# A change to a kernel

A Trainium2 kernel in raw Bass. Each change is traced through the code before it is run; then its result is given, and at the end why.

## The inputs

From the reference program:

~~~python
D_MODEL = 1024
BATCH = 1
SEQ = 512
DEPTH = 1
GRID_W = 64
CTX_LEN = 256
D_MIX = D_MODEL
HEAD_DIM = 64
RW_W = D_MIX // 4
RW_H = RW_W // HEAD_DIM
RW_DH = HEAD_DIM
RW_LW = 64
RW_LA = 64
RW_LG = 128
NA_W = D_MIX // 2
NA_H = NA_W // HEAD_DIM
NA_KR = 8
NA_KC = 16
SC_W = D_MIX - RW_W - NA_W
SC_K = 3
PEER_H = 8
PEER_NKEYS = 128
PEER_N = PEER_NKEYS * PEER_NKEYS
PEER_DQ = 256
PEER_TOPK = 16
PEER_CHUNK = 128
NORM_EPS = 1e-6
GN_EPS = 64e-5
NEG_INF = -1e30
IN_SPLITS = (RW_W, RW_W, RW_W, 2 * RW_LW, 2 * RW_LA, RW_LG, NA_W, NA_W, NA_W, SC_W, SC_W, SC_W)
D_IN = sum(IN_SPLITS)
DEPTH_2 = 2
MEM_LEN = 256
ROPE_THETA = 10000.0
BLOCK = 128
SWA_HEADS = 8
SWA_KV_HEADS = 2
SWA_WINDOW = 128
MLA_HEADS = 8
MLA_Q_RANK = 384
MLA_KV_RANK = 256
MLA_NOPE_DIM = 64
MLA_ROPE_DIM = 32
MLA_V_DIM = 64
A_Q = SWA_HEADS * HEAD_DIM
A_KV = SWA_KV_HEADS * HEAD_DIM
EVEN_IN = A_Q + 2 * A_KV + MLA_Q_RANK + MLA_KV_RANK + MLA_ROPE_DIM
DIL_HEADS = D_MODEL // HEAD_DIM
X_HEADS = 4
def setup_inputs(seed=0):
    out = dict(first_inputs(seed))
    for name, value in second_inputs(seed + 1).items():
        if name != "x":
            out[name + "_2"] = value
    return out
def setup_inputs(seed=0):
    import zlib
    import numpy as np
    out = dict(_drawn_inputs(seed))
    spreads = {}
    factors = {'norm1_g': 6.08,
     'norm2_g': 8.0,
     'rw_w_up': 8.0,
     'rw_a0': 8.0,
     'rw_a_up': 2.726,
     'rw_k_k': 8.0,
     'rw_k_a': 8.0,
     'rw_lnx_g': 8.0,
     'na_rpb': 8.0,
     'l0_mix_norm_2': 8.0,
     'l0_sinks_2': 8.0,
     'l0_q_norm_2': 8.0,
     'l0_kv_norm_2': 8.0,
     'l0_x_norm_2': 8.0,
     'l0_mem_norm_2': 8.0,
     'l0_ffn_norm_2': 6.38,
     'l1_mix_norm_2': 8.0,
     'l1_x_norm_2': 8.0,
     'l1_mem_norm_2': 8.0,
     'l1_ffn_norm_2': 19.692,
     'final_norm_2': 7.886}
    for name, (base, spread) in spreads.items():
        noise = np.random.default_rng([zlib.crc32(name.encode()), seed]).standard_normal(out[name].shape)
        drawn = base * np.exp(spread * noise) if base else spread * noise
        out[name] = jnp.asarray(drawn.astype(out[name].dtype))
    for name, factor in factors.items():
        out[name] = (out[name] * factor).astype(out[name].dtype)
    return out
~~~

## The kernel

This version passes the check below. Parts that the changes do not touch are left out, as marked.

~~~python
from contextlib import ExitStack
import numpy as np
import concourse.bass as bass
from concourse import mybir
F32 = mybir.dt.float32
U32 = mybir.dt.uint32
I32 = mybir.dt.int32
ACT = mybir.ActivationFunctionType
ALU = mybir.AluOpType
AX = mybir.AxisListType.X
P = 128
D = 1024
DC = D // P
T = 512
TT = T // P
TC = 256
TK = T + TC
# ... lines 18 to 22 left out
    def __init__(self, sem, step=1):
        self.sem, self.step, self.value, self.at = sem, step, 0, {}
    def up(self, key):
        self.value += self.step
        assert self.at.setdefault(key, self.value) == self.value, key
        return self.sem, self.step
# ... lines 29 to 35 left out
        self.met, self.latest, self.over, self.steps, self.turn = {}, None, {}, 0, 0
    def wait_ge(self, signal, key):
        if not self.counting:
            v = signal.at[key]
            if self.met.get(signal, 0) < v:
                self.met[signal] = v
                self.e.wait_ge(signal.sem, v)
    def up(self, signal, key=None):
        self.steps += 1
        self.latest = signal, (self.steps if key is None else key)
        return signal.up(self.latest[1])
# ... lines 47 to 49 left out
    def claim(self, place, signal, key):
        if place in self.over:
            self.wait_ge(*self.over[place])
        self.over[place] = signal, key
# ... lines 54 to 74 left out
    for _ in steps or ():
        pass
def constants():
# ... lines 78 to 125 left out
    restart = np.ones((P, 780)); restart[:, ::65] = 0.0
    c["restart"] = restart
# ... lines 128 to 138 left out
    def landed(self, name):
        return self.get("landed_" + name, 16)
# ... lines 141 to 148 left out
def memory(k, A, PS):
    C = k.C
    k.bank = [PS[:, 512 * b:512 * b + 512] for b in range(8)]
# ... lines 152 to 161 left out
    k.XT, k.HT, k.OT = A.take(DC, T), A.take(DC, T), A.take(DC, T)
# ... lines 163 to 167 left out
    k.HC = A.take(DC, TC)
# ... lines 169 to 185 left out
    k.sq_ctx = flat(k.rows_ctx).rearrange("p (a b) -> p a b", b=TC)
    k.rstd_ctx = A.take(TC)
# ... lines 188 to 196 left out
    a.S = [A.take(width) for _ in range(2)]
# ... lines 198 to 218 left out
def column_places(k):
    k.rows_of, k.cg, r = [], {}, 0
    for name, src, n in column_sources(k.I):
        if r // P != (r + n - 1) // P:
            r = P
        k.rows_of.append((k.ROWS[r % P:r % P + n, r // P, :], src.rearrange("(c p) -> c p", p=P)))
# ... lines 225 to 238 left out
    S, na = k.S, k.na
# ... lines 240 to 245 left out
def prelude_sp(k, p):
    S, I, na = k.S, k.I, k.na
# ... lines 248 to 253 left out
    for n, (dst, src) in enumerate(k.rows_of):
        p.e.dma_start(dst, src).then_inc(*p.up(S.landed("rows"), n))
# ... lines 256 to 276 left out
def prelude_pe(k, p):
    S = k.S
# ... lines 279 to 282 left out
    turned_pe(k, p, "ctx", k.rows_ctx, TC // P)
# ... lines 284 to 288 left out
    for j, (tag, sq, n) in enumerate((("lat", k.sq_x, T), ("ctx", k.sq_ctx, TC))):
# ... lines 290 to 315 left out
def prelude_act(k, p):
    S = k.S
    for tag, dst, n in (("x", k.XT, T), ("ctx", k.HC, TC)):
        for c in range(0, DC, 2):
            p.wait_ge(S.transposes_filled, (tag, c))
            p.e.activation(dst[:, c, :], k.bank[c][:, 0:n], ACT.Copy).then_inc(*p.up(S.act_transposed, (tag, c)))
    p.wait_ge(S.columns_ready, 1)
    for j, name in enumerate(("c", "c_ctx")):
        p.e.activation(k.cvec[:, :, j], k.cg[name], ACT.Silu).then_inc(*p.up(S.silu_ready, j))
    for tag, src, sq, over in (("lat", k.XT, k.sq_x, "x"), ("ctx", k.HC, k.sq_ctx, "ctx")):
# ... lines 326 to 328 left out
        for c in range(DC):
            p.e.activation(sq[:, c, :], src[:, c, :], ACT.Square).then_inc(*p.up(S.squared, (tag, c)))
    p.wait_ge(S.landed("constants"), "rot96")
    for j, (tag, r, n) in enumerate((("lat", k.rstd, T), ("ctx", k.rstd_ctx, TC))):
        p.wait_ge(S.norm_filled, tag)
        p.e.activation(r, k.bank[2 + j][:, 0:n], ACT.Sqrt, scale=1.0 / D, bias=k.EPS).then_inc(*p.up(S.norm_root, tag))
    for g in range(ADA):
        p.wait_ge(S.ada_filled, g)
        p.e.activation(k.ada_out[0:2, T * g:T * g + T], k.bank[4 + g % 2][0:2, :], ACT.Copy).then_inc(*p.up(S.ada_rows, g))
    p.wait_ge(S.gains_ready, 1)
    for j, (tag, x) in enumerate((("lat", k.HT), ("ctx", k.HC))):
# ... lines 340 to 343 left out
def prelude_dve(k, p):
    S, na = k.S, k.na
    p.e.memset(k.ROWS, 0.0).then_inc(*p.up(S.rows_zeroed, 0))
    for tag, dst, n in (("x", k.XT, T), ("ctx", k.HC, TC)):
# ... lines 348 to 353 left out
    for tag, src, dst, r in (("lat", k.XT, k.HT, k.rstd), ("ctx", k.HC, k.HC, k.rstd_ctx)):
# ... lines 355 to 357 left out
        for c in range(DC):
            p.e.tensor_tensor(dst[:, c, :], src[:, c, :], r, ALU.mult).then_inc(*p.up(S.normed, (tag, c)))
# ... lines 360 to 367 left out
    for j, (tag, x) in enumerate((("lat", k.HT), ("ctx", k.HC))):
# ... lines 369 to 373 left out
    S, na = k.S, k.na
# ... lines 375 to 380 left out
    S = k.S
# ... lines 382 to 396 left out
    S = k.S
# ... lines 398 to 404 left out
    S = k.S
# ... lines 406 to 411 left out
def matmuls(k, p, b, m, n, slot, c_n, rhs, key):
    for c in range(c_n):
        ins = p.e.matmul(k.bank[b][0:m, 0:n], k.W[slot][:, c, 0:m], rhs(c), start=c == 0, stop=c == c_n - 1,
                         skip_group_check=True)
    ins.then_inc(*p.up(k.S.proj_filled, key))
def load_w(k, p, slot, pieces, key):
    p.claim(("w", slot), k.S.proj_filled, key)
    for j, (c0, w, n, src) in enumerate(pieces):
        p.e.dma_start(k.W[slot][:, 0:n, c0:c0 + w], src).then_inc(
            *p.up(k.S.landed(f"w{slot}"), key if j == len(pieces) - 1 else (key, j)))
class Work:
    def __init__(self, steps):
        self.steps, self.has_qk = steps, steps is None
    def advance(self, n):
        for _ in range(n):
            if self.steps is not None and next(self.steps, None) == "qk":
                self.has_qk = True
# ... lines 429 to 435 stand in the diff
    ended = []
    for u in range(n):
        waiting, ended = ended, []
        if u + 1 < n:
# ... lines 440 to 446 stand in the diff
            if a.ends_tile(u - 1):
                ended.append(u - 1)
        for x in waiting:
            yield "store", x
    yield "rest", 0
    for x in ended:
        yield "store", x
    yield "output", n - 1
    yield "store", n - 1
# ... lines 456 to 458 left out
    return None if j < 0 else (a.name, j // n, j % n)
def attention_sp(k, p, a):
    for i in range(a.n):
        a.prep_sp(k, p, a, i)
def attention_pe(k, p, a):
    S = k.S
# ... lines 465 to 473 stand in the diff
                continue
            if step == "rest":
                run(work.steps)
                continue
            if step == "next":
                work.to_qk()
                continue
            if step == "values":
                a.values_pe(k, p, a, i)
                continue
            tile, c0, w, qa, ka, va, bias, sink = units[u]
            m, nb = ka.shape[1], 0 if bias is None else bias.shape[1]
            if step == "scores":
# ... lines 487 to 494 left out
                for j, b in enumerate(group):
# ... lines 496 to 519 left out
                p.wait_ge(S.output_scaled, key)
                p.claim(("bank", a.store), (S.act_stored, S.dve_stored)[tile % 2], key)
                p.e.transpose(k.bank[a.store][:, 0:P], a.O[tile], k.ident).then_inc(*p.up(S.store_filled, key))
    barrier(k, p, a.name + ">")
def attention_act(k, p, a):
    S = k.S
# ... lines 526 to 534 stand in the diff
                continue
            if step == "rest":
                run(work.steps)
                continue
            if step == "next":
                work.to_qk()
                continue
            if step == "values":
                a.values_act(k, p, a, i)
                continue
# ... lines 545 to 563 left out
            elif step == "weights" and u % 2 == 0:
# ... lines 565 to 569 left out
                p.e.activation(a.PT[0][:, 0:m], k.PS[:, group[0] * 512:group[0] * 512 + m],
                               ACT.Copy).then_inc(*p.up(S.act_weights, key))
            elif step == "store" and tile % 2 == 0:
                p.wait_ge(S.store_filled, key)
                p.e.activation(a.dst(i, tile), k.bank[a.store][:, 0:P], ACT.Copy).then_inc(*p.up(S.act_stored, key))
    barrier(k, p, a.name + ">")
def attention_dve(k, p, a):
    S = k.S
    run(a.prep_dve(k, p, a, 0))
    a.finish_dve(k, p, a, 0)
    barrier(k, p, a.name + "<")
# ... lines 581 to 587 stand in the diff
                continue
            if step == "rest":
                run(work.steps)
                continue
            if step == "next":
                work.to_qk()
# ... lines 594 to 596 left out
                continue
            if step == "values":
                continue
# ... lines 600 to 652 left out
def attend(a, name, n, banks, rate, first, dst):
    a.name, a.n, a.rate = name, n, rate
# ... lines 655 to 661 left out
def product(k, p, b, m, n, slot, c_n, rhs, key):
    for c in range(c_n):
        ins = p.e.matmul(k.bank[b][0:m, 0:n], k.W[slot][:, c, 0:m], rhs(c), start=c == 0, stop=c == c_n - 1,
                         skip_group_check=True)
        if c == c_n - 1:
            ins.then_inc(*p.up(k.S.proj_filled, key))
        if c % 2 or c == c_n - 1:
            yield
def pauses(c_n):
    for _ in range((c_n + 1) // 2):
        yield
# ... lines 673 to 677 left out
def tokens_act(k, p, b, v_t, blocks, key):
    p.wait_ge(k.S.values_filled, key)
    p.e.activation(v_t, k.bank[b][:, 0:blocks * P].rearrange("p (k n) -> p k n", n=P),
                   ACT.Copy).then_inc(*p.up(k.S.values_ready, key))
def rotary_act(k, p, m, raw, b, scale, key, former=None, n=T):
# ... lines 683 to 685 left out
    p.e.activation(raw[0:m, :], k.bank[b][0:m, 0:n], ACT.Copy,
# ... lines 687 to 699 left out
def na_bias_pe(k, p, i):
    S, na = k.S, k.na
    p.wait_ge(S.landed(f"bias{i}"), (2 * i + 1, 1))
    for h in (2 * i, 2 * i + 1):
        for j, (c0, m) in enumerate(NA_PARTS):
# ... lines 705 to 708 left out
def na_bias_dve(k, p, i):
    S, na = k.S, k.na
    for h in (2 * i, 2 * i + 1):
        for j, (c0, m) in enumerate(NA_PARTS):
# ... lines 713 to 721 left out
def na_prep_sp(k, p, a, i):
    for j, col in enumerate(NA_COLUMNS):
# ... lines 724 to 729 left out
def na_prep_pe(k, p, a, i):
    S = k.S
    for j in range(3):
        p.wait_ge(S.landed(f"w{j}"), ("na", i))
        for part, (src, n) in enumerate(((k.HT, T), (k.HC, TC))[:2 if j else 1]):
# ... lines 735 to 739 left out
            p.claim(("bank", 7), (S.act_emptied, S.dve_emptied)[j % 2], key)
            yield from product(k, p, 7, P, n, j, DC, lambda c: src[:, c, :], key)
        if j == 1:
            yield from na_bias_pe(k, p, i)
            yield "qk"
def na_prep_act(k, p, a, i):
    S = k.S
    for j, dst in enumerate((a.q_n, a.k_n, a.v_f)):
        for part, (c0, n) in enumerate(((0, T), (T, TC))[:2 if j else 1]):
            key = "na", i, j, part
            yield from pauses(DC)
            if j % 2 == 0:
# ... lines 752 to 756 left out
                p.e.activation(dst[:, c0:c0 + n], k.bank[7][:, 0:n], ACT.Copy,
                               **(dict(scale=-0.125) if j == 0 else {})).then_inc(*p.up(S.act_emptied, key))
        if j == 1:
            for _ in range(4):
                yield
            yield "qk"
def na_prep_dve(k, p, a, i):
    S = k.S
    for j in range(3):
        for part, (c0, n) in enumerate(((0, T), (T, TC))[:2 if j else 1]):
            key = "na", i, j, part
            yield from pauses(DC)
# ... lines 769 to 772 left out
        if j == 1:
            yield from na_bias_dve(k, p, i)
            yield "qk"
def na_finish_dve(k, p, a, i):
    S = k.S
    p.wait_ge(S.act_emptied, ("na", i, 0, 0))
# ... lines 779 to 781 left out
def na_values_pe(k, p, a, i):
    p.wait_ge(k.S.act_emptied, ("na", i, 2, 1))
# ... lines 784 to 790 left out
def na_setup(k):
# ... lines 792 to 798 left out
    a.prep_sp, a.prep_pe, a.prep_act, a.prep_dve = na_prep_sp, na_prep_pe, na_prep_act, na_prep_dve
    a.finish_dve, a.values_pe, a.values_act = na_finish_dve, na_values_pe, na_values_act
def conv_dve(k, p):
    S, rw = k.S, k.rw
    u = rw.u
    p.e.memset(u, 0.0).then_inc(*p.up(S.vector_step))
    for g in range(2):
        o, w = k.OT[:, 6 + g, :], [k.cg["conv", j][:, g:g + 1] for j in range(3)]
        p.wait_ge(S.act_emptied, ("z_lat", 13 + g))
        p.in_order()
        p.e.tensor_tensor(u[:, 1:T + 1], rw.ZC[:, 2 + g, :], rw.ZC[:, 4 + g, :], ALU.mult).then_inc(*p.up(S.vector_step))
        p.in_order()
        p.e.tensor_scalar(o, u[:, 0:T], w[0], None, ALU.mult).then_inc(*p.up(S.vector_step))
        for j in (1, 2):
            p.in_order()
            p.e.scalar_tensor_tensor(out=o, in0=u[:, j:T + j], scalar=w[j], in1=o, op0=ALU.mult,
# ... lines 815 to 848 stand in the diff
C0 = float(np.exp(-0.5))
class Chunk:
    def __init__(self, A, B, ring, blocks_first):
        self.E1, self.KR = B.take(2, 2, 65), B.take(4, 2, 64)
        if blocks_first:
            self.diagonal_blocks(A)
# ... lines 855 to 869 left out
def rwkv_memory(k, rw, A):
    rw.V = rw.Z[:, 4:6, :]
    rw.mk = {name: A.take(w) for name, w in MASKS}
    rw.g_up, rw.omka = A.take(256), A.take(2)
    rw.Ls, rw.Bd, rw.Kd = A.take(2, 2, 65 * NCH), A.take(2, 2, TK), A.take(2, 2, TK)
    lat, ctx = flat(k.HT), flat(k.HC)
# ... lines 876 to 884 left out
    rw.gate = rw.Z[:, 6:8, TC:TK]
# ... lines 886 to 896 left out
    rw.w_up, rw.a_up, rw.u = over.take(256), over.take(256), over.take(T + 2)
    over.at = rw.sets[1].at
    rw.ZC, rw.restart, rw.lw = over.take(6, T), over.take(65 * NCH), over.take(2, 65 * NCH)
# ... lines 900 to 904 left out
def rwkv_load_sp(k, p):
    S, rw, I = k.S, k.rw, k.I
    for name in COMPUTE:
        p.wait_ge(S.get("ended_stage_" + name, 1), "na>")
    p.e.dma_start(rw.w_up, I["rw_w_up"][0].rearrange("d r c -> (d r) c")).then_inc(*p.up(S.landed("recurrence"), "w_up"))
    p.e.dma_start(rw.a_up, I["rw_a_up"][0].rearrange("d r c -> (d r) c")).then_inc(*p.up(S.landed("recurrence"), "a_up"))
    p.e.dma_start(rw.restart, k.C["restart"]).then_inc(*p.up(S.landed("recurrence"), "restart"))
    for name, w in MASKS:
        p.e.dma_start(rw.mk[name], k.C[name]).then_inc(*p.up(S.landed("recurrence"), name))
    p.e.dma_start(rw.g_up, I["rw_g_up"][0]).then_inc(*p.up(S.landed("recurrence"), "g_up"))
def rwkv_inputs_pe(k, p):
    S, rw = k.S, k.rw
    for _ in range(3):
        yield
    for g in range(2):
        p.wait_ge(S.keys_squared, g)
        for b, (c0, w) in enumerate(HALVES):
            p.claim(("bank", 3 + 2 * g + b), S.keys_root, g)
            ins = p.e.matmul(k.bank[3 + 2 * g + b][:, 0:w], k.headones, rw.sq[:, g, c0:c0 + w], start=True, stop=True,
                             skip_group_check=True)
        ins.then_inc(*p.up(S.keys_filled, g))
    yield
    yield
    p.wait_ge(S.landed("recurrence"), "a_up")
    p.wait_ge(S.tanh_ready, 0)
    for d in range(2):
        h = slice(64 * d, 64 * d + 64)
        for g in range(2):
            for x, up, src, done in ((3, rw.w_up, rw.Z[:, 6, :], S.decay_sigmoid), (5, rw.a_up, rw.Z[:, 7, :], S.rate_sigmoid)):
                for j, (c0, w) in enumerate(HALVES):
                    p.claim(("bank", x + j), done, (d, g))
                    ins = p.e.matmul(k.bank[x + j][:, 0:w], up[h, g * P:g * P + P], src[h, c0:c0 + w], start=True, stop=True,
                                     skip_group_check=True)
# ... lines 938 to 941 left out
    p.wait_ge(S.landed("recurrence"), "g_up")
    p.wait_ge(S.gate_sigmoid, 0)
    for g in range(2):
        p.claim(("bank", 3 + g), S.head_gated, g)
        p.e.matmul(k.bank[3 + g], rw.g_up[:, g * P:g * P + P], rw.Z[:, 8, TC:TK], start=True, stop=True,
# ... lines 947 to 956 left out
def rwkv_inputs_act(k, p):
    S, rw, cg = k.S, k.rw, k.cg
# ... lines 959 to 965 left out
    p.wait_ge(S.act_emptied, ("z_lat", 6))
# ... lines 967 to 991 left out
    p.wait_ge(S.act_emptied, ("z_lat", 8))
    p.e.activation(rw.Z[:, 8, TC:TK], rw.Z[:, 8, TC:TK], ACT.Sigmoid).then_inc(*p.up(S.gate_sigmoid, 0))
    yield
    yield
    for g in range(2):
        p.wait_ge(S.head_filled, ("gate", g))
        p.e.activation(rw.gate[:, g, :], k.bank[3 + g], ACT.Copy).then_inc(*p.up(S.head_gated, g))
def rwkv_inputs_dve(k, p):
    S, rw, cg = k.S, k.rw, k.cg
# ... lines 1001 to 1004 left out
    for g in range(2):
        p.wait_ge(S.act_emptied, ("z_lat", 2 + g))
        p.e.tensor_scalar(rw.KKn[:, g, :], Z[:, 2 + g, :], cg["rw_k_k"][:, g:g + 1], None,
                          ALU.mult).then_inc(*p.up(S.keys_gained, g))
    for g in range(2):
        p.wait_ge(S.keys_root, g)
        p.e.reciprocal(rw.sq[:, g, :], rw.sq[:, g, :]).then_inc(*p.up(S.vector_step))
        p.in_order()
        p.e.tensor_tensor(rw.KKn[:, g, :], rw.KKn[:, g, :], rw.sq[:, g, :], ALU.mult).then_inc(*p.up(S.keys_normed, g))
    p.wait_ge(S.landed("recurrence"), "restart")
    for d in range(2):
        for g in range(2):
            ls = rw.Ls[:, d, g, :]
            p.wait_ge(S.rate_sigmoid, (d, g))
            p.e.tensor_tensor_scan(ls, rw.restart, rw.lw[:, g, :], 0.0, ALU.mult, ALU.add).then_inc(*p.up(S.vector_step))
            p.in_order()
            p.e.tensor_tensor(rw.Bd[:, d, g, :], rw.KKn[:, g, :], rw.sq[:, 0, :], ALU.mult).then_inc(*p.up(S.vector_step))
            p.wait_ge(S.rate_mixed, (d, g))
            p.e.tensor_tensor(rw.Kd[:, d, g, :], Z[:, 2 + g, :], rw.sq[:, 1, :], ALU.mult).then_inc(
# ... lines 1024 to 1031 left out
def bonus_dve(k, p):
    S, rw = k.S, k.rw
    for g in range(2):
        p.wait_ge(S.act_emptied, ("z_lat", g))
        p.in_order()
        p.e.scalar_tensor_tensor(out=rw.ZC[:, g, :], in0=rw.Z[:, g, TC:TK], scalar=k.cg["rw_r_k"][:, g:g + 1],
                                 in1=rw.Z[:, 2 + g, TC:TK], op0=ALU.mult, op1=ALU.mult).then_inc(*p.up(S.bonus_product, g))
    for g in range(2):
        p.wait_ge(S.act_emptied, ("z_lat", 5))
        p.wait_ge(S.head_filled, ("bonus", g))
        p.e.tensor_tensor(rw.bonus[:, g, :], k.bank[6 + g], rw.V[:, g, TC:TK], ALU.mult).then_inc(*p.up(S.bonus_ready, g))
# ... lines 1043 to 1045 left out
    S, rw = k.S, k.rw
# ... lines 1047 to 1055 left out
def rwkv_begin(k, p):
    S = k.S
# ... lines 1058 to 1060 left out
    if p.name == "dve":
        p.wait_ge(S.landed("recurrence"), "g_up")
    if p.name == "pool":
        p.wait_ge(S.landed("recurrence"), "g_up")
        p.wait_ge(S.decay_ready, 1)
        p.wait_ge(S.act_emptied, ("z_lat", 5))
# ... lines 1067 to 1097 left out
def chunk_pe(k, p, c):
    S, rw = k.S, k.rw
# ... lines 1100 to 1104 left out
    for step, (name, left, right, w) in enumerate((
# ... lines 1106 to 1108 left out
        bank = chunk_bank(k, B, c, step)
# ... lines 1110 to 1114 left out
    def turned(step, name, src, signal):
        bank = chunk_bank(k, B, c, step)
        p.claim(chunk_place(B, c, step), signal, (c, name))
        for s in range(4):
            ins = p.e.transpose(bank[:, s * P:s * P + P], src[:, s, :], k.ident)
        ins.then_inc(*p.up(S.chunk_filled, (c, name)))
    def products(step, name, left, right, signal):
        bank = chunk_bank(k, B, c, step)
# ... lines 1123 to 1153 left out
def chunk_act(k, p, c):
    S, rw = k.S, k.rw
# ... lines 1156 to 1162 left out
    for a, h in enumerate(HEAD):
        p.e.activation(B.AB[h, :, h], B.KR[h, :, 0, :], ACT.Copy).then_inc(
            *(p.up(S.chunk_copied, (c, "inputs")) if a else p.up(S.scalar_step)))
    yield
    def copied(step, name, dst):
        p.wait_ge(S.chunk_filled, (c, name))
        p.e.activation(flat(dst), chunk_bank(k, B, c, step), ACT.Copy).then_inc(*p.up(S.chunk_copied, (c, name)))
    for _ in range(3):
        yield
    for step, name, dst in ((3, "Bt", B.Bt), (4, "T0", B.Tb), (5, "Kt", B.Kt), (6, "Vt", B.Vt)):
# ... lines 1173 to 1184 left out
def chunk_dve(k, p, c):
    S, rw = k.S, k.rw
# ... lines 1187 to 1202 left out
    bank = chunk_bank(k, B, c, 0)
# ... lines 1204 to 1211 left out
    for step, name, mask, dst, rows in ((1, "M1", "m_bk", B.NT, B.M1R), (2, "M2", "m_kk", B.M2, B.M2R)):
        src = chunk_bank(k, B, c, step).rearrange("p (d g n) -> p d g n", d=2, g=2)
        m = rw.mk[mask].rearrange("p (d n) -> p d n", d=2)[:, :, None, :].to_broadcast([P, 2, 2, P])
        p.wait_ge(S.chunk_filled, (c, name))
        for a, h in enumerate(HEAD):
            p.e.tensor_tensor(dst[h, :, h].rearrange("p (d g) n -> p d g n", d=2), src[h, :, :, 0:64], m[h, :, :, 0:64],
                              ALU.mult).then_inc(*(p.up(S.chunk_kept, (c, name) if not latent else (c, name, "left")) if a else
                                                   p.up(S.vector_step)))
        if latent:
            p.e.tensor_tensor(rows.rearrange("p (d g) n -> p d g n", d=2), src[:, :, :, 64:P], m[:, :, :, 64:P],
                              ALU.mult).then_inc(*p.up(S.chunk_kept, (c, name)))
        yield
    for _ in range(4):
# ... lines 1225 to 1240 left out
    S, rw = k.S, k.rw
# ... lines 1242 to 1263 left out
    for _ in range(6):
# ... lines 1265 to 1269 left out
        for _ in range(3):
# ... lines 1271 to 1277 left out
    S, rw = k.S, k.rw
# ... lines 1279 to 1304 left out
    S, rw = k.S, k.rw
# ... lines 1306 to 1316 left out
    S, rw = k.S, k.rw
# ... lines 1318 to 1337 left out
def outputs_dve(k, p, c):
    S, rw = k.S, k.rw
    b = state_bank(rw)
    p.wait_ge(S.state_filled, (c, "last"))
    for d in range(2):
        at = first_token(c, d) - TC
# ... lines 1344 to 1348 left out
def chunks(k, p, part, state, outputs):
    k.rw.turn = 0
    for c in range(0, 12, 2):
        both = [part(k, p, c), part(k, p, c + 1)]
        while both:
            both = [x for x in both if next(x, x) is not x]
        if state is None:
            continue
# ... lines 1357 to 1365 left out
    S, rw = k.S, k.rw
# ... lines 1367 to 1373 left out
    S, rw = k.S, k.rw
# ... lines 1375 to 1379 left out
    S, rw = k.S, k.rw
# ... lines 1381 to 1388 left out
    S, rw, cg = k.S, k.rw, k.cg
# ... lines 1390 to 1420 left out
    S = k.S
# ... lines 1422 to 1433 left out
    S = k.S
# ... lines 1435 to 1446 left out
    S = k.S
# ... lines 1448 to 1453 left out
def out_square_act(k, p, h, i):
    S = k.S
    p.wait_ge(S.residual_added, ("w_out", h, i))
    p.e.activation(k.HT[:, 2 * i:2 * i + 2, half(h)], k.XT[:, 2 * i:2 * i + 2, half(h)], ACT.Square).then_inc(
        *p.up(S.residual_squared, ("w_out", h, i)))
def norm2_pe(k, p, h):
    S = k.S
    p.claim(("bank", 7), S.norm_root, ("norm2", h))
    for c in range(DC):
        p.wait_ge(S.residual_squared, ("w_out", h, c // 2))
        ins = p.e.matmul(k.bank[7][:, 0:TH], k.ones, k.HT[:, c, half(h)], start=c == 0, stop=c == DC - 1, skip_group_check=True)
    ins.then_inc(*p.up(S.norm_filled, ("norm2", h)))
def norm2_root_act(k, p, h):
    S = k.S
# ... lines 1468 to 1470 left out
def norm2_shift_act(k, p, h):
    S = k.S
    for c in range(DC):
        x = k.HT[:, c, half(h)]
# ... lines 1475 to 1477 left out
    S = k.S
# ... lines 1479 to 1481 left out
def norm2_scale_dve(k, p, h):
    S = k.S
    p.in_order()
    for c in range(DC):
        p.e.scalar_tensor_tensor(out=k.HT[:, c, half(h)], in0=k.XT[:, c, half(h)], scalar=k.g_2[:, c:c + 1], in1=k.rstd[:, half(h)],
                                 op0=ALU.mult, op1=ALU.mult).then_inc(*p.up(S.normed, (("norm2", h), c)))
def rows_pe(k, p, h):
    S = k.S
    p.wait_ge(S.act_scaled, (("norm2", h), DC - 1))
    for t in range(2):
        for part in range(2):
            b = 2 * t + part
            p.claim(("bank", b), S.act_transposed, ("peer", 2 * h + t, part))
            for c in range(4):
                ins = p.e.transpose(k.bank[b][:, c * P:c * P + P], k.HT[:, part * 4 + c, TH * h + t * P:TH * h + t * P + P], k.ident)
            ins.then_inc(*p.up(S.transposes_filled, ("peer", 2 * h + t, part)))
def rows_act(k, p, h):
    S = k.S
    for t in range(2):
        for part in range(2):
            key = "peer", 2 * h + t, part
            p.wait_ge(S.transposes_filled, key)
            p.e.activation(k.peer.H2[:, 2 * h + t, T * part:T * part + T], k.bank[2 * t + part], ACT.Copy).then_inc(
# ... lines 1505 to 1595 left out
    S = k.S
    h = CHOICES[q][0]
    ws, ks, _, _ = choice_buffers(k, q)
# ... lines 1599 to 1622 left out
def scores_pe(k, p, q):
    S, e = k.S, k.peer
    h, t0, t1 = CHOICES[q]
    ws, ks, _, _ = choice_buffers(k, q)
    cols = slice(t0 * P, t1 * P)
    def query(j, cs):
# ... lines 1629 to 1631 left out
        for c in cs:
            if q == 0 and j == 0:
                p.wait_ge(S.act_scaled, (("norm2", 0), c))
            ins = p.e.matmul(k.bank[4][:, cols], ws[j][:, c, :], k.HT[:, c, cols], start=c == 0, stop=c == DC - 1, skip_group_check=True)
# ... lines 1636 to 1657 left out
def scores_act(k, p, q):
    S, e = k.S, k.peer
    h, t0, t1 = CHOICES[q]
    cols = slice(t0 * P, t1 * P)
    for j in range(2):
# ... lines 1663 to 1665 left out
        p.e.activation(e.Q[:, j, cols], k.bank[4][:, cols], ACT.Copy).then_inc(*p.up(S.query_ready, (q, j)))
        p.wait_ge(S.keys_turned, (q, j))
        p.e.activation(e.KTr[:, j, :], k.bank[6][:, 0:P], ACT.Copy).then_inc(*p.up(S.subkeys_ready, (q, j)))
# ... lines 1669 to 1672 left out
        p.e.activation(flat(e.SC[j])[:, cols], k.bank[5][:, cols], ACT.Copy).then_inc(*p.up(S.key_scores, (q, j)))
# ... lines 1674 to 1686 left out
def window_pe(k, p, h):
    if h == 0:
        yield from second_half_pe(k, p)
        ahead = scores_pe(k, p, 1)
        for cost in ALONE:
            next(ahead)
            next(ahead)
            yield cost
    for q in WINDOWS[h]:
        ahead = scores_pe(k, p, q + 1) if q + 1 < len(CHOICES) else None
        for i, cost in enumerate(choice_costs(q)):
            if ahead and i in PE_AHEAD:
                next(ahead)
            yield cost
def window_act(k, p, h):
    if h == 0:
        yield from second_half_act(k, p)
        ahead = scores_act(k, p, 1)
        for n, cost in enumerate(ALONE):
            for _ in range((0, 1, 3)[n]):
                next(ahead)
            yield cost
    for q in WINDOWS[h]:
        ahead, costs = scores_act(k, p, q + 1) if q + 1 < len(CHOICES) else None, choice_costs(q)
        for i, cost in enumerate(costs):
            if ahead and i in ACT_AHEAD:
                next(ahead)
# ... lines 1714 to 1723 left out
    S = k.S
# ... lines 1725 to 1734 left out
def select_dve(k, p, q):
    S, e = k.S, k.peer
    h, t0, t1 = CHOICES[q]
    n, ts = t1 - t0, slice(t0, t1)
    _, _, CA, EQ = choice_buffers(k, q)
    costs = iter(choice_costs(q))
    for j in range(2):
        p.wait_ge(S.key_scores, (q, j))
        for t in range(t0, t1):
            top16(k, p, e.V1[:, j, t, :], e.I1[:, j, t, :], e.SC[j][:, t, :], (q, j, t))
            yield next(costs)
    p.in_order()
    p.e.tensor_copy(e.I1f[:, :, ts], e.I1[:, :, ts]).then_inc(*p.up(S.vector_step))
    for t in range(t0, t1):
# ... lines 1749 to 1752 left out
        yield next(costs)
    e4 = EQ[:, ts].rearrange("p t (k a) -> p t k a", a=16)
    for j in range(2):
# ... lines 1756 to 1763 left out
        yield next(costs)
# ... lines 1765 to 1768 left out
        yield next(costs)
# ... lines 1770 to 1799 left out
    S, e = k.S, k.peer
# ... lines 1801 to 1825 left out
AHEAD = 27
def peer_steps(k, p, window, beside, second):
    work = table = block = None
    for n, (combine, dots) in enumerate(peer_units()):
        if dots and dots[1] < 2:
            h, t = dots
            if t == 0:
                cost = sum(sum(choice_costs(q)) for q in WINDOWS[h]) + (0 if h else sum(OTHER) + sum(ALONE))
                work, table = Beside(window(k, p, h), cost, AHEAD), beside(k, p, h)
# ... lines 1835 to 1843 left out
        if dots and dots[1] == 1:
            run(work.steps)
            run(table)
            work = table = None
# ... lines 1848 to 1851 left out
    S, e = k.S, k.peer
# ... lines 1853 to 1864 left out
                        p.claim(("bank", b), S.tile_added, (t, half))
# ... lines 1866 to 1870 left out
def peer_act(k, p):
    S, e = k.S, k.peer
    old, x = {}, 0
    first_scores_act(k, p)
    for n, combine, dots, between in peer_steps(k, p, window_act, beside_act, second_act):
        for j in range(KN):
            if combine and j in on_pe(combine[1]):
# ... lines 1878 to 1882 left out
                p.e.activation(e.diag[x % 4], k.ident, ACT.Copy, scale=e.AV[:, (n - 1) % 2, j:j + 1]).then_inc(
# ... lines 1884 to 1891 left out
    S, e = k.S, k.peer
# ... lines 1893 to 2004 left out
    S = k.S
# ... lines 2006 to 2035 left out
    S = k.S
    if h == 1:
        for _ in range(14):
# ... lines 2039 to 2079 left out
def beside_act(k, p, h):
    S = k.S
    if h in (0, 1):
        for _ in range(14 if h else 14 + LATER):
# ... lines 2084 to 2088 left out
    if h in (1, 2):
        for half in range(2):
# ... lines 2091 to 2093 left out
            p.e.activation(k.MT[:, 4 * half:4 * half + 4, P * (h - 1):P * h], k.bank[7].rearrange("p (a b) -> p a b", b=P),
                           ACT.Copy).then_inc(*p.up(S.mem_turned, (h - 1, half)))
    if h == 3:
        for c in range(DC):
            p.e.activation(k.MN[:, c, :], k.MT[:, c, :], ACT.Square).then_inc(*p.up(S.mem_squared, c))
        for _ in range(6):
            yield
        p.wait_ge(S.norm_filled, "mem")
        p.e.activation(k.mem_r, k.bank[7][:, 0:TC], ACT.Sqrt, scale=1.0 / D, bias=k.EPS).then_inc(*p.up(S.norm_root, "mem"))
    if h in (4, 6):
        l = (h - 4) // 2
        for j in range(8):
# ... lines 2106 to 2108 left out
            if j < 4:
                p.e.activation(k.mem_k[l][:, j, :], k.bank[7][:, 0:TC], ACT.Copy).then_inc(*p.up(S.mem_ready, (l, j)))
            else:
                p.e.activation(k.mem_v[l][:, :, P * (j - 4):P * (j - 3)], k.bank[7][:, 0:TC].rearrange("p (a b) -> p a b", b=P),
                               ACT.Copy).then_inc(*p.up(S.mem_ready, (l, j)))
            yield
def beside_dve(k, p, h):
    S = k.S
    if h in (0, 1):
        for _ in range(0 if h else LATER):
# ... lines 2119 to 2157 left out
        for _ in range(8):
# ... lines 2159 to 2177 left out
    for _ in range(n):
        p.e.matmul(k.bank[b][:, 0:P], k.ident, k.ident, start=True, stop=True, skip_group_check=True)
def load_wide(k, p, key, pieces, over=None):
# ... lines 2181 to 2183 left out
    for j, (dst, src) in enumerate(pieces(k.wide[d])):
        p.e.dma_start(dst, src).then_inc(*p.up(k.S.landed(f"wide{d}"), (key, j)))
# ... lines 2186 to 2219 left out
def square_act(k, p, a, tag, i, norm=None, gain=None):
    S = k.S
    p.wait_ge(S.residual_added, (tag, i))
    if a.late and norm is not None:
        for c in (2 * i, 2 * i + 1):
            p.e.activation(a.u[:, c, :], a.X[:, c, :], ACT.Copy, scale=k.cg[gain][:, c:c + 1]).then_inc(*p.up(S.act_scaled, (norm, c)))
    p.e.activation(pairs(squares_of(a, i, tag)), a.X[:, 2 * i:2 * i + 2, :], ACT.Square).then_inc(*p.up(S.residual_squared, (tag, i)))
def sum_dve(k, p, a, tag, i):
    S = k.S
# ... lines 2229 to 2237 left out
    S = k.S
# ... lines 2239 to 2247 left out
    S = k.S
# ... lines 2249 to 2268 left out
    S = k.S
# ... lines 2270 to 2284 left out
    S = k.S
# ... lines 2286 to 2312 left out
    S, e, h = k.S, k.peer, a.h_id
# ... lines 2314 to 2331 left out
    S = k.S
# ... lines 2333 to 2404 left out
    S, filled = k.S, 0
    for step, u in unit_order(units):
# ... lines 2407 to 2450 left out
            p.claim(("bank", 4), (S.act_stored, S.dve_stored)[x.tile % 2], key)
            p.e.transpose(k.bank[4][:, 0:P], a.O[x.tile], k.ident).then_inc(*p.up(S.store_filled, key))
def units_act(k, p, a, name, units, fill, rate):
    S = k.S
    for step, u in unit_order(units):
# ... lines 2456 to 2480 left out
        elif step == "weights" and u % 2 == 0:
# ... lines 2482 to 2484 left out
            p.e.activation(a.PT[0][:, 0:x.m], k.bank[4][:, 0:x.m], ACT.Copy).then_inc(*p.up(S.act_weights, key))
        elif step == "store" and x.tile % 2 == 0:
            p.wait_ge(S.store_filled, key)
            p.e.activation(x.dst, k.bank[4][:, 0:P], ACT.Copy).then_inc(*p.up(S.act_stored, key))
def units_dve(k, p, a, name, units, fill, rate):
    S, stored = k.S, {}
    for step, u in unit_order(units):
# ... lines 2492 to 2543 left out
def rotate_act(k, p, a, j, src, scale, key, rows=P, made=None):
    n = src.shape[1]
    p.wait_ge(made or k.S.proj_filled, key)
    p.e.activation(a.raw[0:rows, j, 0:n], src, ACT.Copy, **({} if scale is None else dict(scale=scale))).then_inc(
# ... lines 2548 to 2570 left out
        to = slot.rearrange("p (c n) -> p c n", n=256)
# ... lines 2572 to 2578 left out
    S, h = k.S, a.h_id
    norm = "l0_mix", h
    def two(bank, name, last=0):
# ... lines 2582 to 2619 left out
def inputs_act(k, p, a):
    S, h = k.S, a.h_id
# ... lines 2622 to 2630 left out
    p.e.activation(k.swa_v[:, 2 * h:2 * h + 2, :], k.bank[5][:, 0:TH].rearrange("p (a b) -> p a b", b=P),
                   ACT.Copy).then_inc(*p.up(S.values_ready, ("swa", h)))
# ... lines 2633 to 2639 left out
    p.e.activation(a.CQ[:, 0:2, :], pairs(k.bank[6]), ACT.Copy).then_inc(*p.up(S.act_emptied, ("in", h, "cq01")))
# ... lines 2641 to 2648 left out
    p.e.activation(k.CKV[:, 1, TH * h:TH * h + TH], k.bank[5][:, 0:TH], ACT.Copy).then_inc(*p.up(S.scalar_step))
# ... lines 2650 to 2652 left out
    for _ in range(n):
        yield from product_pause(DC)
def inputs_dve(k, p, a):
    S, h = k.S, a.h_id
# ... lines 2657 to 2689 left out
    S, h = k.S, a.h_id
# ... lines 2691 to 2740 left out
def latent_act(k, p, a):
    S, h = k.S, a.h_id
# ... lines 2743 to 2748 left out
    for t in range(2 * h + 2):
        yield 4 * MM
        p.wait_ge(S.proj_filled, ("latent_v", h, t))
        p.e.activation(a.mla_v[:, t, :], k.bank[6], ACT.Copy).then_inc(*p.up(S.act_emptied, ("latent_v", h, t)))
    for i in range(4):
# ... lines 2754 to 2761 left out
        for j in range(2):
# ... lines 2763 to 2769 left out
            if h:
                p.e.activation(a.mla_k[i % 2][0:64, j, :], k.bank[j][0:64], ACT.Copy).then_inc(
                    *p.up(S.act_emptied, ("latent_k", h, i, j)))
            elif j:
                p.e.activation(a.mla_k[i % 2][0:64], pairs(k.bank[0][0:64]), ACT.Copy).then_inc(
# ... lines 2775 to 2779 left out
    S, h = k.S, a.h_id
# ... lines 2781 to 2836 left out
    S, h = k.S, a.h_id
# ... lines 2838 to 2848 left out
def cross_act(k, p, a, l):
    S, h = k.S, a.h_id
    for j in range(2):
# ... lines 2852 to 2854 left out
        p.e.activation(a.q[:, 2 * j:2 * j + 2, :], pairs(k.bank[6 + j]), ACT.Copy, scale=-float(P ** -0.5)).then_inc(
# ... lines 2856 to 2866 left out
    I, h = k.I, a.h_id
# ... lines 2868 to 2876 left out
    S, h = k.S, a.h_id
# ... lines 2878 to 2908 left out
    S, h = k.S, a.h_id
# ... lines 2910 to 2920 left out
        for _ in range(4 if i else 0):
# ... lines 2922 to 2925 left out
    S, h = k.S, a.h_id
# ... lines 2927 to 2941 left out
        for _ in range(4 if i else 0):
# ... lines 2943 to 2953 left out
    S, h = k.S, a.h_id
# ... lines 2955 to 2980 left out
def dilated_act(k, p, a):
    S, h = k.S, a.h_id
    for i in range(4):
# ... lines 2984 to 2994 left out
        p.e.activation(a.dil_v[:, :, 256 * i:256 * i + 256], pairs(k.bank[1]), ACT.Copy).then_inc(*p.up(S.values_ready, ("dil", h, i)))
# ... lines 2996 to 2998 left out
    S, h = k.S, a.h_id
# ... lines 3000 to 3033 left out
    S, h = k.S, a.h_id
# ... lines 3035 to 3042 left out
    S, h = k.S, a.h_id
# ... lines 3044 to 3051 left out
def result_act(k, p, a):
    h = a.h_id
    for t in range(2):
        p.wait_ge(k.S.transposes_filled, ("out", h, t, 0))
        p.e.activation(a.rows_out[:, t, 0:T], k.bank[result_bank(h, t, 0)], ACT.Copy).then_inc(*p.up(k.S.act_transposed, ("out", h, t)))
# ... lines 3057 to 3186 left out
    I = k.I
# ... lines 3188 to 3197 left out
    S = k.S
# ... lines 3199 to 3245 left out
        k.I, k.C, k.out, k.S = I, C, out, Signals(nc, ctx)
# ... lines 3247 to 3292 left out
~~~

## The check

Each version is built for the chip and then run in the instruction-level simulator with its race detector on. The run must end, and the outputs must be finite and agree with the reference within bounds. A version can fail by a data race, a semaphore race, a deadlock, NaN or inf, wrong values, a read of memory that it has not written, or a refusal by the build. The simulator fills memory that was never written with NaN and refuses most reads of bytes that still belong to an earlier tile.

## Change 1, to the kernel above

~~~diff
--- before.py
+++ after.py
@@ -429,7 +429,7 @@
     def to_qk(self):
         while not self.has_qk:
             self.advance(1)
-def attention_order(a):
+def attention_order(a, i):
     n = len(a.units(0))
     yield "scores", 0
     yield "values", 0
@@ -440,7 +440,7 @@
             yield "scores", u + 1
         else:
             yield "next", u
-        yield "project", a.rate
+        yield "project", a.rate + (i == a.n - 1)
         yield "weights", u
         if u:
             yield "output", u - 1
@@ -465,9 +465,9 @@
     run(a.prep_pe(k, p, a, 0))
     barrier(k, p, a.name + "<")
     for i in range(a.n):
-        work = Work(a.prep_pe(k, p, a, i + 1) if i + 1 < a.n else None)
+        work = Work(a.prep_pe(k, p, a, i + 1) if i + 1 < a.n else z_early_pe(k, p))
         units = a.units(i)
-        for step, u in attention_order(a):
+        for step, u in attention_order(a, i):
             key = a.name, i, u
             if step == "project":
                 work.advance(u)
@@ -526,9 +526,9 @@
     run(a.prep_act(k, p, a, 0))
     barrier(k, p, a.name + "<")
     for i in range(a.n):
-        work = Work(a.prep_act(k, p, a, i + 1) if i + 1 < a.n else None)
+        work = Work(a.prep_act(k, p, a, i + 1) if i + 1 < a.n else z_early_act(k, p))
         units = a.units(i)
-        for step, u in attention_order(a):
+        for step, u in attention_order(a, i):
             key = a.name, i, u
             if step == "project":
                 work.advance(u)
@@ -581,7 +581,7 @@
     for i in range(a.n):
         work = Work(a.prep_dve(k, p, a, i + 1) if i + 1 < a.n else None)
         units = a.units(i)
-        for step, u in attention_order(a):
+        for step, u in attention_order(a, i):
             key = a.name, i, u
             if step == "project":
                 work.advance(u)
@@ -815,34 +815,55 @@
                                      op1=ALU.add).then_inc(*p.up(S.vector_step))
         p.in_order()
         p.e.tensor_tensor(o, o, rw.ZC[:, g, :], ALU.mult).then_inc(*p.up(S.vector_step))
-Z_LAT = (2, 3, 6, 7, 9, 10, 11, 12, 13, 14, 8, 0, 1, 4, 5)
-Z_BLOCKS = [("z_ctx", i) for i in range(2, 8)] + [("z_lat", i) for i in Z_LAT]
+Z_EARLY = [("z_ctx", 2), ("z_ctx", 3), ("z_lat", 2), ("z_ctx", 6), ("z_lat", 3), ("z_ctx", 7), ("z_lat", 6), ("z_ctx", 4),
+           ("z_ctx", 5)]
+Z_LAT = (7, 9, 10, 11, 12, 13, 14, 8, 0, 1, 4, 5)
+Z_BLOCKS = Z_EARLY + [("z_lat", i) for i in Z_LAT]
 def z_place(k, tag, i):
     rw = k.rw
     return rw.ZC[:, i - 9, :] if i > 8 else rw.Z[:, i, 0:TC] if tag == "z_ctx" else rw.Z[:, i, TC:TK]
 def z_sp(k, p):
     for n, (tag, i) in enumerate(Z_BLOCKS):
-        if n == 9:
+        if n == len(Z_EARLY) + 3:
             rwkv_load_sp(k, p)
         col = i * P if i < 9 else 2688 + (i - 9) * P
         load_w(k, p, n % 3, [(0, P, DC, columns(k.I["w_in"][0], col, P))], (tag, i))
-def z_pe(k, p, beside):
-    for n, (tag, i) in enumerate(Z_BLOCKS):
+def z_early_pe(k, p):
+    yield "qk"
+    for n, (tag, i) in enumerate(Z_EARLY):
         u = n % 3
         src, w = (k.HC, TC) if tag == "z_ctx" else (k.HT, T)
         p.wait_ge(k.S.landed(f"w{u}"), (tag, i))
+        p.claim(("bank", 7), k.S.act_emptied, (tag, i))
+        yield from product(k, p, 7, P, w, u, DC, lambda c: src[:, c, :], (tag, i))
+def z_early_act(k, p):
+    yield "qk"
+    for tag, i in Z_EARLY:
+        yield from pauses(DC)
+        w = TC if tag == "z_ctx" else T
+        p.wait_ge(k.S.proj_filled, (tag, i))
+        p.e.activation(z_place(k, tag, i), k.bank[7][:, 0:w], ACT.Copy).then_inc(*p.up(k.S.act_emptied, (tag, i)))
+def z_pe(k, p, beside):
+    for _ in range(3):
+        next(beside)
+    for n, (tag, i) in enumerate(Z_BLOCKS):
+        if n < len(Z_EARLY):
+            continue
+        u = n % 3
+        p.wait_ge(k.S.landed(f"w{u}"), (tag, i))
         p.claim(("bank", u), k.S.act_emptied, (tag, i))
-        matmuls(k, p, u, P, w, u, DC, lambda c: src[:, c, :], (tag, i))
-        if tag == "z_lat":
-            next(beside, None)
+        matmuls(k, p, u, P, T, u, DC, lambda c: k.HT[:, c, :], (tag, i))
+        next(beside, None)
     run(beside)
 def z_act(k, p, beside):
+    for _ in range(3):
+        next(beside)
     for n, (tag, i) in enumerate(Z_BLOCKS):
-        w = TC if tag == "z_ctx" else T
+        if n < len(Z_EARLY):
+            continue
         p.wait_ge(k.S.proj_filled, (tag, i))
-        p.e.activation(z_place(k, tag, i), k.bank[n % 3][:, 0:w], ACT.Copy).then_inc(*p.up(k.S.act_emptied, (tag, i)))
-        if tag == "z_lat":
-            next(beside, None)
+        p.e.activation(z_place(k, tag, i), k.bank[n % 3], ACT.Copy).then_inc(*p.up(k.S.act_emptied, (tag, i)))
+        next(beside, None)
     run(beside)
 MASKS = (("m_bk", 256), ("m_kk", 256), ("m_first", 128), ("m_last", 128), ("m_level", 256))
 HALVES = ((0, 512), (512, 256))
~~~

### Trace

1. The hunks in order:
   - `attention_order(a, i)` yields `a.rate + (i == a.n - 1)`.
   - The PE and ACT attention loops replace `None` in the last trip with `z_early_pe` / `z_early_act`. DVE only passes `i`.
   - `Z_EARLY` holds nine blocks, `Z_LAT` twelve, and `Z_BLOCKS` is still 21 long.
   - `rwkv_load_sp` moves from n=9 to n=12.
   - The early generators use bank 7, slots `w0..w2`, `proj_filled`, `act_emptied` and `rw.Z`.
   - `z_pe` / `z_act` step `beside` three times, skip n<9, and use banks 0..2 for the rest.

2. Call sites. Three loops call `attention_order`, and all three now pass `i`. DVE keeps `Work(... else None)`: `has_qk` is True, `advance` skips on `None`, and `run` iterates `steps or ()`. The extra advance is therefore harmless there.

3. Generator protocol. `to_qk` loops until "qk" is seen. Both new generators yield "qk" first, so the loop ends. `lambda c: src[:, c, :]` is consumed by `yield from product` within the same trip, so late binding of `src` does no harm.

4. Pacing of PE against ACT, with DC=8:
   - `product` yields after c=1,3,5,7, which is four yields. `pauses(8)` gives (8+1)//2 = 4.
   - Advance 1 is "qk". On advances 2..5 PE issues z_ctx 2 with `proj_filled`, while ACT pauses.
   - On advance 6 PE claims bank 7 and waits for `act_emptied ("z_ctx", 2)`. ACT on its advance 6 waits for `proj_filled ("z_ctx", 2)`, already issued, and copies.
   - A middle trip, n=4 (z_lat 3), begins at advance 18 in the same way.
   - The last, n=8 (z_ctx 5), is drained by "rest", which stands at the same position in both sequences.

   Could PE be stuck at "rest" while ACT needs a later PE step? PE's remaining waits are for weights and for ACT copies. ACT reaches "rest" after steps whose producers precede PE's "rest". The pattern is that of `na_prep_pe` / `na_prep_act`. No cycle forms in the printed lines.

5. Bank 7. The first early claim is ordered behind whatever PE last claimed there. The last `na` projection leaves `act_emptied ("na", n-1, 2, 1)`, and `na_values_pe` waits for that same key. The bank that values use is left out; in earlier trips values(i) was followed by bank 7 claims of prep i+1, the same sequence. Each copy reads only `[:, 0:w]`, with w 256 or 512, and `product` writes exactly that width within one bank. Every `start=c == 0` opens a fresh group in that bank, so the PSUM written-bits are cleared each time.

6. Weight slots:
   - SP load n goes to slot n%3 and claims `proj_filled` of the previous user.
   - Loads 0..2 wait for the last `na` projections; load 3 waits for n=0; load 8 for n=5; loads 9, 10, 11 for n=6, 7, 8.
   - All those producers come before PE's `na>` barrier.
   - Only then does `rwkv_load_sp` wait for `ended_stage_* "na>"`, and load 12 follows.

   Would n=9 have been needed earlier? PE after the barrier wants loads 9..11, all issued before SP blocks. With the old number SP would merely have stopped sooner. Whether SP has another wait between `attention_sp` and `z_sp` is left out.

7. Recurrence constants. `rwkv_inputs_pe` first waits for `a_up` in its sixth segment. Segments 1..3 are the upfront `next` calls; segments 4, 5, 6 follow n=9, 10, 11. SP issues those DMAs after load 11, whose claim n=8 is met, and after `na>`. The issue needs nothing from PE beyond n=11, so this wait can be met.

8. `beside` counting. Before, 15 z_lat blocks gave 15 steps. Now 3+12=15. Segments 1..3 used to follow z_lat 2, 3, 6, which are all in `Z_EARLY`. Segment 4 follows z_lat 7 as before. Neither unguarded `next(beside)` hits the end on PE, which has more than five yields. ACT's first segments are partly left out; DVE's `keys_gained` needs z_lat 2 and 3, copied before the barrier, so ACT can receive them.

9. Semaphore keys. ACT alone raises `act_emptied` with the z keys, and PE alone raises `proj_filled`. Each z key is raised once, so `at.setdefault` holds. Readers that relied on z_ctx preceding z_lat: `Z[:, 2 + g, :]` spans both, and z_ctx 2 and 3 come before z_lat 2 and 3 in `Z_EARLY`. z_ctx 4 and 5 precede z_lat 4 and 5. z_ctx 6 and 7 precede z_lat 6 and 7.

10. Banks 0..2 in `z_pe`. n=9, 10, 11 claim banks 0, 1, 2. The old owners are attention users, ended by the `na>` barrier. Later ones (n=12) claim `act_emptied` of n=9. Width T is right, since every remaining block is z_lat. `k.bank[n % 3]` is 512 wide and so is the destination.

11. Destinations during attention. All nine early blocks have i between 2 and 7, so `z_place` returns `rw.Z` and never `rw.ZC`. `rw.ZC` sits in `over`, from `rw.sets[1].at`. Could `rw.Z` share bytes with attention buffers still in use? `rwkv_memory` begins with `rw.V = rw.Z[:, 4:6, :]`, so `rw.Z` was taken before the stage's own allocation. Its exact place is left out, and the printed lines show no overlap. HT and HC, which the projections read, are not changed by the printed attention steps; the recurrence buffers laid over them are filled only after `na>`.

12. Legality. ACT reads PSUM fp32 and writes SBUF fp32, and the operands are whole-partition. TensorE writes one bank. `ACT.Copy` is an existing use.

13. Weighing. Deadlock closes by the slot and barrier order of step 6 and by the matching four pauses. Bank 7 is protected by `p.claim(("bank", 7), k.S.act_emptied, (tag, i))`. The riskiest new access is ACT's write to `rw.Z` before `na>`; the printed allocation order does not prove separate bytes. A data race there would be the first failure if it does overlap. The forecast is a pass.

Verdict before the run: it passes the check (chance of passing: 76 in 100).

### Result

The version failed with a semaphore race.

~~~text
SemaphoreRace: PE (I-2016) waits for semaphore $160 landed_recurrence >= 32, which can be met by SP (I-195) (incremented it to 16), SP (I-196) (incremented it to 32) and also by SP (I-202) (incremented it to 128), SP (I-203) (incremented it to 144): on hardware the wait may pass after either.
~~~

## Trying a fix

PE's wait for `landed_recurrence >= 32` counts `w_up` (I-195, to 16) and `a_up` (I-196, to 32). `rwkv_load_sp` issues nine DMAs in a row on one semaphore, so I-202 (to 128) is the fifth mask, `m_level`, and I-203 (to 144) is `g_up`. A DMA spreads over engines that nothing orders, so increments of later DMAs can fill 32 while `a_up` is incomplete. With `if n == 9:` PE's preceding waits for loads 9 to 11 were for DMAs queued behind these nine, which likely hid this. The move to `n == len(Z_EARLY) + 3` puts those loads in front. DVE's `"restart"` wait (48) has the same slip: `keys_root` follows PE's segment after n=9. The repair must leave no uncounted increment; waiting for `"g_up"`, 144, at both places does so and keeps SP's new order.

~~~diff
--- before.py
+++ after.py
@@ -947,5 +947,5 @@
     yield
     yield
-    p.wait_ge(S.landed("recurrence"), "a_up")
+    p.wait_ge(S.landed("recurrence"), "g_up")
     p.wait_ge(S.tanh_ready, 0)
     for d in range(2):
@@ -1033,5 +1033,5 @@
         p.in_order()
         p.e.tensor_tensor(rw.KKn[:, g, :], rw.KKn[:, g, :], rw.sq[:, g, :], ALU.mult).then_inc(*p.up(S.keys_normed, g))
-    p.wait_ge(S.landed("recurrence"), "restart")
+    p.wait_ge(S.landed("recurrence"), "g_up")
     for d in range(2):
         for g in range(2):
~~~

Both waits now count all nine completions, so no later increment of the printed load can stand in for a missing one. SP issues the nine without a wait between them, and needs nothing from PE past load 11, so no cycle arises. Later `"g_up"` waits of PE and DVE become repeats that `met` drops. The remaining risk is a fault hidden so far: the place of `rw.Z` during attention, or a left-out reader that leaned on the old load order. Chance of passing: 79 in 100.

The patched version passed the check.

The pass confirms that both waits at 144 satisfy the check; the patched version was not run on a chip. The patch cures the fault. It gives up starting on `w_up`, `a_up` and `restart` while the masks and `g_up` are in flight. "The repair must leave no uncounted increment" is too strict: ordered increments are safe, and separate semaphores would also do. DVE's hunk was not tested alone, and what hid the fault before stays a guess.

## Why change 1 failed

An increment that a wait did not count is safe when it is ordered after the wait, or after the increments that the wait counted. In the changed version neither order is there: SP issues the nine DMAs without a wait between them, and nothing orders them across DMA engines. The messages do not show what kept the version before the change clean. A guess is that PE's `landed` waits for loads 9, 10 and 11, which SP issued behind the constants, already had `w_up` and `a_up` landed before PE reached the wait; such waits on PE do not order one increment of the constants after another.

A run on the chip can go wrong too: the Trainium skill's DMA page states that when DMAs in flight share a semaphore, a partial wait can pass before the earlier data lands. PE could then read stale `w_up` or `a_up`. It also says completion is not FIFO per issuing engine: a later DMA's full count covers earlier ones only on the DMA engines it uses, so the old protection rested on the later loads using every engine that the constants used (not run).

The trace in hindsight. Step 7 met the faulty wait and closed it with "so this wait can be met". It asked only whether the count would arrive, never which increments could supply it. It even placed the wait after n=11 and the constants after load 11, the two facts needed.

Step 6 compared the old and new issue points and said that with the old number "SP would merely have stopped sooner". It missed that PE's waits for loads 9 to 11 formerly followed the constants on SP's queue. Step 9 limited the semaphore check to `act_emptied` and `proj_filled` and left out `landed("recurrence")`. Step 13 named a data race on `rw.Z` as the first failure to expect and never considered a semaphore race; the patched version passed with the writes to `rw.Z` where the change had put them.

To carry over. When a change moves a batch of DMAs that share one semaphore, find every wait for less than the batch's full total and check what orders the remaining increments after the wait or after the counted ones; waiting for the full total needs no such order.
